# A change to a kernel

A Trainium2 kernel in raw Bass. Each change is traced through the code before it is run; then its result is given, and at the end why.

## The inputs

From the reference program:

~~~python
D_MODEL = 1024
BATCH = 1
SEQ = 512
DEPTH = 2
DEC_BATCH = 1
DEC_SEQ = 256
PAST_LEN = 128
GRID_W = 64
NORM_EPS = 1e-6
GLA_HEADS = 4
GLA_DK = 64
GLA_DV = 128
GLA_RANK = 16
GLA_GATE_NORM = 16.0
GLA_CHUNK = 64
FNET_GROUPS = 4
FNET_GW = 128
ATTN_HEADS = 8
KV_HEADS = 2
HEAD_DIM = 128
ROPE_THETA = 10000.0
Q_BLOCK = 128
FFN_HIDDEN = -(-8 * D_MODEL // (3 * 256)) * 256
AB_IN = 2 * GLA_HEADS * GLA_DK + 2 * GLA_HEADS * GLA_DV + 2 * GLA_RANK + FNET_GROUPS * FNET_GW
AB_OUT = GLA_HEADS * GLA_DV + FNET_GROUPS * FNET_GW
C_IN = (ATTN_HEADS + 2 * KV_HEADS) * HEAD_DIM
kernel_name = 'hybrid_gla_fnet_axial_gqa_encoder'
_drawn_inputs = setup_inputs
def setup_inputs(seed: int = 0) -> dict:
    key = jax.random.key(seed)
    ks = jax.random.split(key, 24)
    ne = (DEPTH + 1) // 2
    no = DEPTH // 2
    f32 = jnp.float32
    def nrm(k, shape, scale):
        return jax.random.normal(k, shape, f32) * scale
    def gain(k, shape):
        return 1.0 + 0.01 * jax.random.normal(k, shape, f32)
    return {
        'x_prompt': nrm(ks[0], (BATCH, SEQ, D_MODEL), 1.0),
        'x_sample': nrm(ks[1], (DEC_BATCH, DEC_SEQ, D_MODEL), 1.0),
        'ab_norm': gain(ks[2], (ne, D_MODEL)),
        'ab_w_in': nrm(ks[3], (ne, D_MODEL, AB_IN), D_MODEL ** -0.5),
        'gla_up_f': nrm(ks[4], (ne, GLA_RANK, GLA_HEADS * GLA_DK), GLA_RANK ** -0.5),
        'gla_bias_f': nrm(ks[5], (ne, GLA_HEADS * GLA_DK), 0.1),
        'gla_up_b': nrm(ks[6], (ne, GLA_RANK, GLA_HEADS * GLA_DK), GLA_RANK ** -0.5),
        'gla_bias_b': nrm(ks[7], (ne, GLA_HEADS * GLA_DK), 0.1),
        'gla_out_norm': gain(ks[8], (ne, GLA_DV)),
        'ab_w_out': nrm(ks[9], (ne, AB_OUT, D_MODEL), AB_OUT ** -0.5),
        'c_norm': gain(ks[10], (no, D_MODEL)),
        'c_w_in': nrm(ks[11], (no, D_MODEL, C_IN), D_MODEL ** -0.5),
        'c_q_norm': gain(ks[12], (no, HEAD_DIM)),
        'c_k_norm': gain(ks[13], (no, HEAD_DIM)),
        'c_w_out': nrm(ks[14], (no, ATTN_HEADS * HEAD_DIM, D_MODEL), (ATTN_HEADS * HEAD_DIM) ** -0.5),
        'ffn_norm': gain(ks[15], (DEPTH, D_MODEL)),
        'ffn_w_gate': nrm(ks[16], (DEPTH, D_MODEL, FFN_HIDDEN), D_MODEL ** -0.5),
        'ffn_w_up': nrm(ks[17], (DEPTH, D_MODEL, FFN_HIDDEN), D_MODEL ** -0.5),
        'ffn_w_down': nrm(ks[18], (DEPTH, FFN_HIDDEN, D_MODEL), FFN_HIDDEN ** -0.5),
    }
def setup_inputs(seed=0):
    import zlib
    import numpy as np
    out = dict(_drawn_inputs(seed))
    spreads = {}
    factors = {'ab_norm': 5.455,
     'gla_bias_f': 4.393,
     'gla_bias_b': 4.549,
     'gla_out_norm': 8.0,
     'c_norm': 8.0,
     'c_q_norm': 23.482,
     'c_k_norm': 8.0,
     'ffn_norm': 5.987}
    for name, (base, spread) in spreads.items():
        noise = np.random.default_rng([zlib.crc32(name.encode()), seed]).standard_normal(out[name].shape)
        drawn = base * np.exp(spread * noise) if base else spread * noise
        out[name] = __import__('jax').numpy.asarray(drawn.astype(out[name].dtype))
    for name, factor in factors.items():
        out[name] = (out[name] * factor).astype(out[name].dtype)
    return out
~~~

## The kernel

This version passes the check below. Parts that the changes do not touch are left out, as marked.

~~~python
from contextlib import ExitStack
import numpy as np
import concourse.bass as bass
import concourse.mybir as mybir
from concourse.alu_op_type import AluOpType as ALU
ACT = mybir.ActivationFunctionType
F32 = mybir.dt.float32
F32R = mybir.dt.float32r
AX = mybir.AxisListType
P = 128
D = 1024
KT = D // P
SEQ, DEC = 512, 256
TOK = SEQ + DEC
TT = TOK // P
HALF = TOK // 2
HT = TT // 2
EPS = 1e-6
HEADS, DK, DV, RANK, CHUNK = 4, 64, 128, 16, 64
NCH = TOK // CHUNK
GATE_NORM = 16.0
FG, FW = 4, 128
AH, KVH, HD = 8, 2, 128
# ... lines 24 to 29 left out
C_Q, C_K, C_V = 0, HEADS * DK, 2 * HEADS * DK
C_R = C_V + HEADS * DV
C_L = C_R + HEADS * DV
C_F = C_L + 2 * RANK
AB_UNITS = ([("l", 0, C_L)] + [("q", j, C_Q + P * j) for j in range(2)] + [("k", j, C_K + P * j) for j in range(2)]
            + [("v", j, C_V + P * j) for j in range(4)] + [("r", j, C_R + P * j) for j in range(4)]
            + [("f", j, C_F + P * j) for j in range(4)])
EARLY_UNITS, EARLY_KT = 3, AH - 3
C_UNITS = ([("k", j, (AH + j) * HD) for j in range(KVH)] + [("v", j, (AH + KVH + j) * HD) for j in range(KVH)]
           + [("q", j, j * HD) for j in range(AH)] + [("o", j, j * P) for j in range(EARLY_UNITS)])
QK = [(n, kind, j) for n, (kind, j, _) in enumerate(C_UNITS) if kind in "qk"]
# ... lines 41 to 47 left out
BASE, _n = {}, 0
for _name, _k in SEGMENTS:
    BASE[_name] = _n
    _n += _k
N_WEIGHTS = BASE["store"] - KT
FNET_END = BASE["ab_out"]
CHAIN = {"ab": 0, "o": 1, "ffn0": 1 + HEADS, "c": 2 + HEADS, "qk": 3 + HEADS, "ffn1": 3 + HEADS + len(QK)}
COL = {"ab": 0, "ffn0": KT, "c": 2 * KT, "ffn1": 3 * KT, "out": 4 * KT, "qn": 4 * KT + 1, "kn": 4 * KT + 2,
       "bias": 4 * KT + 3, "eps": 4 * KT + 7}
N_COL = 4 * KT + 8
SEQS = ((0, SEQ // CHUNK), (SEQ // CHUNK, NCH))
# ... lines 59 to 64 stand in the diff
    for _s, _len in ((0, SEQ), (SEQ, DEC)):
        for _q in range(_len // P):
            STEPS.append((len(ITEMS), _h, _s, _len, _q))
        ITEMS.append((_h, _s, _len))
        LAST_STEP.append(len(STEPS) - 1)
HEAD_STEPS = len(STEPS) // AH
# ... lines 71 to 73 left out
UNIT_OF = [n for n, _, _ in QK]
LAG = 3
for _n, (_kind, _j, _) in enumerate(C_UNITS):
# ... lines 77 to 100 left out
def reads(n):
    return n + 1 - max(0, min(n + 1, FNET_END) - BASE["fnet"])
def trunk_kernel(nc, x_prompt, x_sample, ab_w_in, ab_w_out, c_w_in, c_w_out, w_gate, w_up, w_down,
                 columns, up_pad, tables, rope, dft, y_prompt, y_sample):
    ctx = ExitStack()
    with ctx:
        place = [-(-nc.sbuf_base // 32) * 32]
        def at(name, shape, offset, dt=F32):
            return nc.alloc_sbuf_tensor_at(name, [P, *shape], dt, offset=offset)
        def fresh(nbytes):
            place[0] += -(-nbytes // 32) * 32
            return place[0] - -(-nbytes // 32) * 32
        KB3 = TOK * 4
        x = at("x", [KT, TOK], fresh(KT * KB3))
        A = fresh(2 * KT * KB3)
        B = fresh(2 * KT * KB3)
        Dreg = fresh(32768)
        Treg = fresh(6 * KB3)
        raw = at("w_raw", [2, KT, P], fresh(2 * SLOT * 4))
        whi = at("w_hi", [2, KT, P], fresh(2 * SLOT * 4), F32R)
        wlo = at("w_lo", [2, KT, P], fresh(2 * SLOT * 4), F32R)
        rstd = at("rstd", [2, HALF], fresh(KB3))
# ... lines 123 to 133 stand in the diff
        assert place[0] <= nc.sbuf_usable_end, (place[0], nc.sbuf_usable_end)
        ident, mask, rot = tab[:, 0, :], tab[:, 1:3, :], tab[:, 3, :]
        pairA = at("pair_a", [KT, 2, TOK], A, F32R)
        pairB = at("pair_b", [KT, 2, TOK], B, F32R)
        T = [at(f"t{j}", [TOK], Treg + j * KB3) for j in range(6)]
        x_tok = at("x_tok", [TT, D], B)
        y_tok = at("y_tok", [TT, D], A)
        gcum = at("gcum", [4, TOK], B)
        q_ab = at("q_ab", [2, TOK], B + 4 * KB3)
        k_ab = at("k_ab", [2, TOK], B + 6 * KB3)
        v_ab = at("v_ab", [TT, HEADS * DV], B + 8 * KB3)
        r_ab = at("r_ab", [4, TOK], B + 12 * KB3)
        f_ab = at("f_ab", [FG, TOK], Dreg)
        o_ab = at("o_ab", [HEADS, TOK], Dreg + 4 * KB3)
# ... lines 148 to 157 stand in the diff
        v_flat = [T[5], sumsq]
        ropes = at("ropes", [2, TOK], Dreg + 6 * KB3)
        probs = [T[5], sumsq, upw]
        probs = [probs[0][:, 0:SEQ], probs[1][:, 0:SEQ], probs[2][:, :, :].rearrange("p a b -> p (a b)")]
        probsT = [at("probs_t", [4, SEQ], Dreg + 8 * KB3),
                  at("sample_t", [11, TOK], Treg + 5 * KB3)[:, 0:11:10, SEQ:TOK]]
        unit_ps = ctx.enter_context(nc.psum_tensor("unit_ps", [P, 2, 2, 512], F32))
        misc_ps = ctx.enter_context(nc.psum_tensor("misc_ps", [P, 4, 512], F32))
        def ups(n):
            return unit_ps[:, n % 2, :, 0:HALF]
        def two(ap):
            return ap.rearrange("p (a b) -> p a b", a=2)
        def sem(name):
            return ctx.enter_context(nc.semaphore(name))
        x_landed = [sem(f"x_landed{j}") for j in range(2)]
        tables_landed = sem("tables_landed")
        rope_landed = sem("rope_landed")
        weights_landed = [sem(f"weights_landed{j}") for j in range(2)]
        hi_split, lo_split = sem("hi_split"), sem("lo_split")
        unit_done, unit_read = sem("unit_done"), sem("unit_read")
        h_hi, h_lo = sem("h_hi"), sem("h_lo")
        sq_ready, sq_summed, sum_zeroed = sem("sq_ready"), sem("sq_summed"), sem("sum_zeroed")
        colsum_done, root_done, inv_done = sem("colsum_done"), sem("root_done"), sem("inv_done")
        bc_done, bc_read = sem("bc_done"), sem("bc_read")
        const_ready = sem("const_ready")
        half_done, half_read, q_scaled = sem("half_done"), sem("half_read"), sem("q_scaled")
        reset_ready = sem("reset_ready")
        vT_done, vT_read = sem("vT_done"), sem("vT_read")
# ... lines 186 to 192 stand in the diff
        kv_done, kv_added, state_sum = sem("kv_done"), sem("kv_added"), sem("state_sum")
        att_done, att_masked = sem("att_done"), sem("att_masked")
        o_done, o_read = sem("o_done"), sem("o_read")
        osq_ready, o_gated = sem("osq_ready"), sem("o_gated")
        mixed_hi, mixed_lo = sem("mixed_hi"), sem("mixed_lo")
        f_hi, f_lo = sem("f_hi"), sem("f_lo")
        wave_done, wave_hi, wave_lo = sem("wave_done"), sem("wave_hi"), sem("wave_lo")
        y_done = sem("y_done")
        silu_done, prod_done, act_hi, act_lo = sem("silu_done"), sem("prod_done"), sem("act_hi"), sem("act_lo")
        qk_sq, qk_gain, rot_done, rot_read = sem("qk_sq"), sem("qk_gain"), sem("rot_done"), sem("rot_read")
        qk_cos, qk_sum, qk_hi, qk_lo = sem("qk_cos"), sem("qk_sum"), sem("qk_hi"), sem("qk_lo")
        s_done, s_max, s_neg, s_exp, s_inv, s_norm = (sem("s_done"), sem("s_max"), sem("s_neg"), sem("s_exp"),
                                                      sem("s_inv"), sem("s_norm"))
        pT_done, pT_read, pv_done, pv_hi, pv_lo = (sem("pT_done"), sem("pT_read"), sem("pv_done"), sem("pv_hi"),
                                                   sem("pv_lo"))
        y_stored = sem("y_stored")
# ... lines 209 to 214 stand in the diff
            else:
                eng.wait_ge(unit_done, BASE["fnet"] + 1)
        def token_product(eng, part, g):
            if g < FG - 1:
                eng.wait_ge(y_done, (FG - 1) * part + g + 1)
            else:
                eng.wait_ge(unit_done, BASE["fnet"] + 5 + part)
        block = ctx.enter_context(nc.Block())
        @block.sync
        def _(sp):
# ... lines 225 to 243 left out
            for layer in range(2):
                if layer:
# ... lines 246 to 250 left out
                    for n in range(KT):
                        first = EARLY_KT if n < EARLY_UNITS else 0
                        weights(BASE["c_out"] - KT + n, c_w_out[first * P:, n * P:(n + 1) * P], KT - first)
                first = 0
# ... lines 255 to 270 left out
        def _(pe):
# ... lines 272 to 287 left out
            def column_sums(g, squares):
                for m in range(TT):
                    last = pe.matmul(misc_ps[:, 0, 2 * m:2 * m + 2], squares[:, m * P:(m + 1) * P], ones[:, :],
                                     start=True, stop=True)
                last.then_inc(colsum_done, 1)
            def broadcast(g):
                pe.wait_ge(inv_done, g + 1)
                if g:
                    pe.wait_ge(bc_read, broadcasts(g) - 1)
                for m in range(TT):
                    last = pe.matmul(misc_ps[:, 1 + m // HT, (m % HT) * P:(m % HT + 1) * P],
                                     inv[:, g % 2, m:m + 1].to_broadcast([P, P]), ident, start=True, stop=True)
                last.then_inc(bc_done, 1)
            def trunk_norm(g, r):
                pe.wait_ge(sq_summed, KT * (r + 1))
                column_sums(g, sumsq)
                broadcast(g)
            pe.wait_ge(tables_landed, 48)
            pe.wait_ge(const_ready, 1)
            pe.wait_ge(x_landed[0], 16)
            pe.wait_ge(x_landed[1], 16)
            for n in range(KT):
                if n >= 2:
                    pe.wait_ge(unit_read, reads(n - 2))
                for m in range(TT):
# ... lines 313 to 318 stand in the diff
                if AB_UNITS[j - 1][0] == "v":
                    k = AB_UNITS[j - 1][1]
                    pe.wait_ge(unit_read, reads(n - 1))
                    if k == 0:
                        pe.wait_ge(z_read, 4)
                    elif k >= 2:
                        pe.wait_ge(vT_read, k - 1)
                    for m in range(TT):
                        last = pe.transpose(misc_ps[:, 2 * (k % 2) + m // HT, (m % HT) * P:(m % HT + 1) * P],
                                            T[1 + k % 2][:, m * P:(m + 1) * P], ident)
                    last.then_inc(vT_done, 1)
                if j == 0:
                    trunk_norm(CHAIN["ab"], 0)
                if j in (2, 3):
                    pe.wait_ge(unit_read, reads(BASE["ab"]))
                    pe.wait_ge(bc_read, 1)
                    for t in range(2):
                        dt = 2 * (j - 2) + t
                        if dt >= 2:
                            pe.wait_ge(z_read, dt - 1)
                        for h in range(2):
# ... lines 340 to 415 stand in the diff
            for j in range(4):
                n = BASE["fnet"] + 1 + j
                pe.wait_ge(lo_split, n - KT + 1)
                for g in range(FG):
                    for kk in range(2):
                        k = 2 * j + kk
                        part, m = k // 4, k % 4
                        last = product3(misc_ps[:, g, :], wave[:, 0, g, m, part * FW:(part + 1) * FW],
                                        wave[:, 1, g, m, part * FW:(part + 1) * FW],
# ... lines 425 to 481 left out
            def attention_scores(j):
                _, h, s0, ln, qt = STEPS[j]
# ... lines 484 to 487 left out
                kv = h // (AH // KVH)
# ... lines 489 to 501 left out
            def values(a):
                h, s0, ln = ITEMS[a]
                kv = h // (AH // KVH)
# ... lines 505 to 561 left out
            for j in range(KT):
                n = BASE["c_out"] + j
                first = EARLY_KT if j < EARLY_UNITS else 0
# ... lines 565 to 574 left out
        def _(act):
# ... lines 576 to 590 left out
            def finish(f, n_read, r, gain, pair, tile):
                if not isinstance(f, int) or f:
                    act.wait_ge(sq_summed, f)
                act.wait_ge(unit_read, n_read)
                act.activation(pair[:, tile, 0, :], x[:, tile, :], ACT.Copy,
                               scale=cols[:, bass.ds(COL[gain] + tile, 1)] if not isinstance(tile, int)
                               else cols[:, COL[gain] + tile:COL[gain] + tile + 1]).then_inc(h_hi, 1)
                act.activation(T[2][:, :], x[:, tile, :], ACT.Square).then_inc(sq_ready, 1)
            def root_of(g, width):
                act.wait_ge(colsum_done, g + 1)
                act.activation(root[:, g % 2, :], misc_ps[:, 0, 0:2 * TT:2], ACT.Sqrt, scale=1.0 / width,
                               bias=cols[:, COL["eps"]:COL["eps"] + 1]).then_inc(root_done, 1)
            def values_turned(turned, ps, out):
# ... lines 604 to 609 stand in the diff
            for f in range(KT):
                finish(f, reads(f), 0, "ab", pairA, f)
            root_of(CHAIN["ab"], D)
            for j, (kind, k, _) in enumerate(AB_UNITS):
                n = BASE["ab"] + j
                ahead(n)
                if AB_UNITS[j - 1][0] == "v":
                    k_last = AB_UNITS[j - 1][1]
                    values_turned(k_last + 1, misc_ps[:, 2 * (k_last % 2):2 * (k_last % 2) + 2, 0:HALF],
                                  v_ab[:, :, k_last * DV:(k_last + 1) * DV])
                if j in (2, 3):
                    for dt in (2 * (j - 2), 2 * (j - 2) + 1):
                        t = T[3 + dt % 2]
                        act.wait_ge(z_read, dt + 1)
                        if dt >= 2:
                            act.wait_ge(gate_ready, dt - 1)
                        act.activation(t[:, :], gcum[:, dt, :], ACT.Abs).then_inc(log_step, 1)
                        act.wait_ge(log_step, 2 * dt + 1)
# ... lines 628 to 676 stand in the diff
                               ACT.Copy).then_inc(wave_hi, 1)
                if i % HT == HT - 1 and g + 2 < FG:
                    group_hi(g + 2)
            for j in range(5):
                ahead(BASE["fnet"] + j)
            for part, (s0, ln) in enumerate(((0, SEQ), (SEQ, DEC))):
                if part:
                    ahead(BASE["fnet"] + 5)
                for g in range(FG):
                    token_product(act, part, g)
                    act.activation(pairB[:, HEADS + g, 0, s0:s0 + ln], misc_ps[:, g, 0:ln], ACT.Copy).then_inc(mixed_hi, 1)
# ... lines 688 to 723 left out
            def head_root(i):
# ... lines 725 to 728 left out
                act.activation(root[:, g % 2, :], misc_ps[:, bank, 0:2 * TT:2], ACT.Sqrt, scale=1.0 / HD,
                               bias=cols[:, COL["eps"]:COL["eps"] + 1]).then_inc(root_done, 1)
# ... lines 731 to 737 left out
            def exponentials(j):
                _, h, s0, ln, qt = STEPS[j]
# ... lines 740 to 742 left out
                act.activation(probs[j % 3][:, 0:ln], misc_ps[:, j % 2, 0:ln], ACT.Exp,
                               scale=q_scale[:, h, s0 // P + qt:s0 // P + qt + 1], bias=negmax[:, j % 2, 1:2],
                               accum_out=expsum[:, j % 2, 0:1]).then_inc(s_exp, 1)
            def flipped(j):
                a, _, _, ln, qt = STEPS[j]
# ... lines 748 to 780 left out
        def _(dve):
# ... lines 782 to 798 left out
            def inverse(g):
                dve.wait_ge(root_done, g + 1)
                if g >= 2:
                    dve.wait_ge(bc_done, broadcasts(g - 2))
                dve.reciprocal(inv[:, g % 2, :], root[:, g % 2, :]).then_inc(inv_done, 1)
# ... lines 804 to 824 left out
            for j, (kind, k, _) in enumerate(AB_UNITS):
# ... lines 826 to 840 left out
                if j in (2, 3):
                    d = j - 2
                    for dt in (2 * d, 2 * d + 1):
                        dve.wait_ge(z_done, dt + 1)
                        bank = 2 * (dt % 2)
                        dve.tensor_scalar(two(gcum[:, dt, :]), misc_ps[:, bank:bank + 2, 0:HALF],
                                          cols[:, COL["bias"] + dt:COL["bias"] + dt + 1], None, ALU.add).then_inc(z_read, 1)
                    for dt in (2 * d, 2 * d + 1):
                        dve.wait_ge(log_ready, dt + 1)
                        if dt:
                            dve.wait_ge(gate_summed, dt)
                        dve.scalar_tensor_tensor(T[5][:, :], gcum[:, dt, :], 0.0, T[3 + dt % 2][:, :], ALU.min,
                                                 ALU.subtract).then_inc(gate_ready, 1)
                        dve.wait_ge(gate_ready, dt + 1)
# ... lines 855 to 929 stand in the diff
                                  wave[:, 0, g, m:m + 2, :].bitcast(F32), ALU.subtract).then_inc(wave_lo, 1)
                if i % HT == HT - 1 and g + 2 < FG:
                    group_lo(g + 2)
            for j in range(5):
                ahead(BASE["fnet"] + j)
            for part, (s0, ln) in enumerate(((0, SEQ), (SEQ, DEC))):
                if part:
                    ahead(BASE["fnet"] + 5)
                for g in range(FG):
                    dve.wait_ge(mixed_hi, HEADS + FG * part + g + 1)
                    dve.tensor_tensor(pairB[:, HEADS + g, 1, s0:s0 + ln], misc_ps[:, g, 0:ln],
                                      pairB[:, HEADS + g, 0, s0:s0 + ln].bitcast(F32), ALU.subtract).then_inc(mixed_lo, 1)
            def out_projection(seg, r=None, gain=None, pair=None):
                n0 = BASE[seg]
                dve.wait_ge(unit_read, reads(n0 - 1))
                def add(n, slot, tile):
# ... lines 946 to 1015 left out
            def largest(j):
                _, h, s0, ln, qt = STEPS[j]
# ... lines 1018 to 1066 left out
        def _(pool):
            def sum_squares(f):
                pool.wait_ge(sq_ready, f + 1)
                pool.tensor_tensor(sumsq[:, :], sumsq[:, :], T[2][:, :], ALU.add).then_inc(sq_summed, 1)
            def squares(r, g_last):
                if g_last is not None:
                    pool.wait_ge(colsum_done, g_last + 1)
# ... lines 1074 to 1076 left out
                    for f in range(KT):
                        if f:
                            pool.wait_ge(sq_summed, f)
                        sum_squares(f)
                    return
                with pool.Fori(0, KT) as i:
# ... lines 1083 to 1098 stand in the diff
                    n0 = BASE[f"gate_up{layer}{c}"]
                    with pool.Fori(0, tiles) as i:
                        pool.wait_ge(silu_done, done + 1 + i)
                        pool.wait_ge(unit_read, reads(n0 + 1) + 2 * i)
                        pool.tensor_tensor(T[1][:, :], T[0][:, :], T[1][:, :], ALU.mult).then_inc(prod_done, 1)
                        pool.wait_ge(act_hi, done + 1 + i)
                        pool.tensor_tensor(pairB[:, i, 1, :], T[1][:, :], pairB[:, i, 0, :].bitcast(F32),
                                           ALU.subtract).then_inc(act_lo, 1)
# ... lines 1107 to 1127 left out
def _tables():
    ident = np.eye(P)
    i = np.arange(P)
    same = (i[:, None] // CHUNK) == (i[None, :] // CHUNK)
# ... lines 1132 to 1140 left out
def _rope():
# ... lines 1142 to 1145 left out
    for fn in (np.cos, np.sin):
        rows = []
# ... lines 1148 to 1159 left out
    both = (np.concatenate([c, -s]) / np.sqrt(SEQ * FW)).reshape(8, P, SEQ)
# ... lines 1161 to 1163 left out
    both = (np.concatenate([c, -s]) / np.sqrt(DEC * FW)).reshape(4, P, DEC)
    out[5] = np.concatenate(list(both), axis=1)
    return out.astype(np.float32)
def kernel(x_prompt, x_sample, ab_norm, ab_w_in, gla_up_f, gla_bias_f, gla_up_b, gla_bias_b, gla_out_norm, ab_w_out,
# ... lines 1168 to 1172 left out
    eps = np.full((P, 1), EPS, np.float32)
# ... lines 1174 to 1195 left out
~~~

## The check

Each version is built for the chip and then run in the instruction-level simulator with its race detector on. The run must end, and the outputs must be finite and agree with the reference within bounds. A version can fail by a data race, a semaphore race, a deadlock, NaN or inf, wrong values, a read of memory that it has not written, or a refusal by the build. The simulator fills memory that was never written with NaN and refuses most reads of bytes that still belong to an earlier tile. The race detector takes semaphore waits and drains, with what follows from them, as order. Queue order serves between TensorE's matmuls and transposes, except in the row-tile case below; on another engine it does not order a compute instruction's write after an earlier compute instruction's read, whatever the distance. It also counts as data races, when nothing orders them, two engines on one PSUM bank and 32-partition quadrant, reads included; two matmuls from different row tiles of one tiling mode into one bank and quadrant; and two Pool instructions in which different Q7 cores both read or both write the same 16 partitions, the cores being counted from each operand's start partition. A wait on an engine's compute instruction covers its earlier compute instructions. Most reads of SBUF or PSUM bytes last written under another tensor's name are refused, padding included.

## Change 1, to the kernel above

~~~diff
--- before.py
+++ after.py
@@ -59,6 +59,8 @@
 STATES = ([(c, c + 1, c == a) for a, b in SEQS for c in range(a, b - 1)],
           [(c, c - 1, c == b - 1) for a, b in SEQS for c in range(b - 1, a, -1)])
 NS = len(STATES[0])
+SIDE = ([("wave", i) for i in range(HT)] + [("head", 0), ("head", 1)] + [("wave", i) for i in range(HT, 2 * HT)]
+        + [("head", 2), ("head", 3)] + [("wave", i) for i in range(2 * HT, FG * HT)])
 FIRSTS = ({a for a, _ in SEQS}, {b - 1 for _, b in SEQS})
 STEPS, ITEMS, LAST_STEP = [], [], []
 for _h in range(AH):
@@ -123,11 +125,14 @@
         sumsq = at("sumsq", [TOK], fresh(KB3))
         tab = at("tab", [4, P], fresh(4 * P * 4))
         cols = at("cols", [N_COL], fresh(N_COL * 4))
-        upw = at("upw", [4, P], fresh(4 * P * 4))
+        upw_at = fresh(4 * P * 4)
+        upw = at("upw", [4, P], upw_at)
         ones = at("ones", [2], fresh(32))
         root = at("root", [2, TT], fresh(64))
         inv = at("inv", [2, TT], fresh(64))
         q_scale = at("q_scale", [AH, TT], fresh(AH * TT * 4))
+        root_o = at("root_o", [HEADS * TT], fresh(HEADS * TT * 4))
+        inv_o = at("inv_o", [HEADS * TT], fresh(HEADS * TT * 4))
         dec = at("dec", [4, NCH], fresh(4 * NCH * 4))
         negmax = at("negmax", [2, 2], fresh(32))
         expsum = at("expsum", [2, 2], fresh(32))
@@ -148,10 +153,14 @@
         reset = at("reset", [2, TOK], Dreg + 8 * KB3)
         ranks = T[0]
         qpad = at("qpad", [HEADS, TOK], A)
-        kin = at("kin", [2, TOK], A + 4 * KB3)
-        kintok = at("kintok", [2, TT, 2, P], A + 6 * KB3)
-        state = at("state", [NCH, 2, P], A + 10 * KB3)
-        fpair = at("fpair", [2, 2, TOK], Dreg + 4 * KB3, F32R)
+        kintok = at("kintok", [2, TT, 2, P], A + 4 * KB3)
+        state = at("state", [NCH, 2, P], A + 8 * KB3)
+        kin = at("kin", [2, TOK], Dreg + 8 * KB3)
+        probs_ab = T[0:3] + [at(f"masked{j}", [HEADS * P], A + 12 * KB3 + j * HEADS * P * 4) for j in range(3)]
+        o_sq = at("o_sq", [HEADS, TOK], A + 4 * KB3)
+        kv_sum = at("kv_sum", [2, P], upw_at)
+        decayed = [T[3], T[5]]
+        fpair = [at("fpair0", [2, TOK], Dreg + 8 * KB3, F32R), at("fpair1", [2, TOK], Treg, F32R)]
         wave = at("wave", [2, FG, TT, 2 * FW], A, F32R)
         kpair = at("kpair", [KVH, 2, TOK], Dreg, F32R)
         v_c = at("v_c", [TT, KVH * HD], Dreg + 4 * KB3)
@@ -186,7 +195,7 @@
         z_done, z_read, log_ready, log_step = sem("z_done"), sem("z_read"), sem("log_ready"), sem("log_step")
         gate_ready, gate_summed = sem("gate_ready"), sem("gate_summed")
         r_silu = sem("r_silu")
-        pad_zeroed = sem("pad_zeroed")
+        kintok_zeroed = sem("kintok_zeroed")
         exp_pos, exp_neg, decay_ready = sem("exp_pos"), sem("exp_neg"), sem("decay_ready")
         q_gated, k_gated = sem("q_gated"), sem("k_gated")
         kT_done, kT_read = sem("kT_done"), sem("kT_read")
@@ -209,6 +218,8 @@
         def flip_bank(j):
             return misc_ps[:, 2, :] if j % 2 == 0 else unit_ps[:, 1, 0, :]
         values_bank = unit_ps[:, 1, 1, :]
+        def keys_banks(t):
+            return misc_ps[:, 2 * t:2 * t + 2, :]
         def wave_product(eng, i):
             if i < FG * HT - 1:
                 eng.wait_ge(wave_done, i + 1)
@@ -313,6 +324,18 @@
                     last = pe.transpose(unit_ps[:, n % 2, m // HT, (m % HT) * P:(m % HT + 1) * P],
                                         x_tok[:, m, n * P:(n + 1) * P], ident)
                 last.then_inc(unit_done, 1)
+            def turn_keys(d, t):
+                pe.wait_ge(k_gated, 2 * d + t + 1)
+                if d == 0 and t == 0:
+                    pe.wait_ge(vT_read, HEADS)
+                elif d and t == 0:
+                    pe.wait_ge(state_sum, NS)
+                elif d:
+                    pe.wait_ge(att_masked, TT)
+                for m in range(TT):
+                    last = pe.transpose(keys_banks(t)[:, m // HT, (m % HT) * P:(m % HT + 1) * P],
+                                        kin[:, t, m * P:(m + 1) * P], ident)
+                last.then_inc(kT_done, 1)
             for j, (kind, _, _) in enumerate(AB_UNITS):
                 n = BASE["ab"] + j
                 linear(n, n % 2, pairA, KT, (h_lo, KT, reads(n - 2)))
@@ -340,76 +363,87 @@
                             last = pe.matmul(misc_ps[:, 2 * t + h, 0:HALF], upw[0:2 * RANK, dt, :],
                                              ranks[0:2 * RANK, h * HALF:(h + 1) * HALF], start=True, stop=True)
                         last.then_inc(z_done, 1)
+                if j >= len(AB_UNITS) - 2:
+                    turn_keys(0, j - len(AB_UNITS) + 2)
+            def keys_values(d, i):
+                c = STATES[d][i][0]
+                if i >= 2:
+                    pe.wait_ge(state_sum, NS * d + i - 1)
+                for t in range(2):
+                    for e in range(2):
+                        last = pe.matmul(misc_ps[e * DK:(e + 1) * DK, i % 2, t * P:(t + 1) * P],
+                                         kintok[:, t, c // 2, c % 2, e * DK:(e + 1) * DK],
+                                         v_ab[:, c // 2, (2 * t + e) * DV:(2 * t + e + 1) * DV],
+                                         start=True, stop=True)
+                last.then_inc(kv_done, 1)
+            def chunk_scores(d, m):
+                pe.wait_ge(q_gated, 2 * d + 2)
+                if m >= 2:
+                    pe.wait_ge(att_masked, TT * d + m - 1)
+                for h in range(HEADS):
+                    last = pe.matmul(misc_ps[:, 2 + m % 2, h * P:(h + 1) * P], kin[:, h // 2, m * P:(m + 1) * P],
+                                     qpad[:, h, m * P:(m + 1) * P], start=True, stop=True)
+                last.then_inc(att_done, 1)
+            def head_column_sums(m):
+                pe.wait_ge(osq_ready, m + 1)
+                for h in range(HEADS):
+                    at_column = 2 * (h * TT + m)
+                    last = pe.matmul(unit_ps[:, 1, 0, at_column:at_column + 2], o_sq[:, h, m * P:(m + 1) * P], ones[:, :],
+                                     start=True, stop=True)
+                if m == TT - 1:
+                    last.then_inc(colsum_done, HEADS)
             for d in range(2):
-                for t in range(2):
-                    dt = 2 * d + t
-                    pe.wait_ge(k_gated, dt + 1)
-                    if dt == 0:
-                        pe.wait_ge(vT_read, HEADS)
-                    elif t == 1:
-                        pe.wait_ge(kT_read, dt)
+                pe.wait_ge(kT_read, 2 * d + 2)
+                if d == 0:
+                    pe.wait_ge(kintok_zeroed, 2)
+                for i in range(NS):
+                    keys_values(d, i)
+                    if 0 <= i - 2 < TT:
+                        chunk_scores(d, i - 2)
+                pe.wait_ge(state_sum, NS * (d + 1))
+                for m in range(TT):
+                    pe.wait_ge(att_masked, TT * d + m + 1)
+                    if d or m >= 2:
+                        pe.wait_ge(o_read, TT * d + m - 1)
                     else:
-                        pe.wait_ge(state_sum, NS)
-                    for m in range(TT):
-                        last = pe.transpose(misc_ps[:, m // HT, (m % HT) * P:(m % HT + 1) * P],
-                                            kin[:, t, m * P:(m + 1) * P], ident)
-                    last.then_inc(kT_done, 1)
-                pe.wait_ge(kT_read, 2 * d + 2)
-                for i, (c, _, _) in enumerate(STATES[d]):
-                    if i >= 2:
-                        pe.wait_ge(state_sum, NS * d + i - 1)
-                    for t in range(2):
-                        for e in range(2):
-                            last = pe.matmul(misc_ps[e * DK:(e + 1) * DK, i % 2, t * P:(t + 1) * P],
-                                             kintok[:, t, c // 2, c % 2, e * DK:(e + 1) * DK],
-                                             v_ab[:, c // 2, (2 * t + e) * DV:(2 * t + e + 1) * DV],
-                                             start=True, stop=True)
-                    last.then_inc(kv_done, 1)
-                def scores(m):
-                    if d or m:
-                        pe.wait_ge(att_masked, TT * d + m)
-                    for h in range(HEADS):
-                        last = pe.matmul(misc_ps[:, 2, h * P:(h + 1) * P], kin[:, h // 2, m * P:(m + 1) * P],
-                                         qpad[:, h, m * P:(m + 1) * P], start=True, stop=True)
-                    last.then_inc(att_done, 1)
-                pe.wait_ge(q_gated, 2 * d + 2)
-                pe.wait_ge(state_sum, NS * (d + 1))
-                scores(0)
-                for m in range(TT):
-                    if m + 1 < TT:
-                        scores(m + 1)
-                    pe.wait_ge(att_masked, TT * d + m + 1)
-                    if d or m:
-                        pe.wait_ge(o_read, TT * d + m)
+                        pe.wait_ge(unit_read, reads(BASE["fnet"] - 1))
                     for h in range(HEADS):
                         inter = [c for c in (2 * m, 2 * m + 1) if c not in FIRSTS[d]]
-                        last = pe.matmul(misc_ps[:, 3, h * P:(h + 1) * P], v_ab[:, m, h * DV:(h + 1) * DV],
-                                         T[m % 2][:, h * P:(h + 1) * P], start=True, stop=not inter)
+                        last = pe.matmul(unit_ps[:, 0, m % 2, h * P:(h + 1) * P], v_ab[:, m, h * DV:(h + 1) * DV],
+                                         probs_ab[m][:, h * P:(h + 1) * P], start=True, stop=not inter)
                         for c in inter:
                             o = (c % 2) * CHUNK
-                            last = pe.matmul(misc_ps[:, 3, h * P + o:h * P + o + CHUNK], state[:, c, h // 2, :],
+                            last = pe.matmul(unit_ps[:, 0, m % 2, h * P + o:h * P + o + CHUNK], state[:, c, h // 2, :],
                                              qpad[:, h, c * CHUNK:(c + 1) * CHUNK], start=False, stop=c == inter[-1])
                     last.then_inc(o_done, 1)
-            for h in range(HEADS):
-                g = CHAIN["o"] + h
-                pe.wait_ge(osq_ready, h + 1)
-                if h:
-                    pe.wait_ge(root_done, g)
-                column_sums(g, T[2 + h % 2])
-                if h:
-                    broadcast(g - 1)
-            broadcast(CHAIN["o"] + HEADS - 1)
+                    if d == 0 and m in (2, 4):
+                        turn_keys(1, m // 2 - 1)
+                    if d and m:
+                        head_column_sums(m - 1)
+            head_column_sums(TT - 1)
             n = BASE["fnet"]
-            pe.wait_ge(lo_split, n - KT + 1)
-            pe.wait_ge(bc_read, CHAIN["o"] + HEADS)
-            for i in range(FG * HT):
+            for what, i in SIDE:
+                if what == "head":
+                    pe.wait_ge(inv_done, CHAIN["o"] + HEADS)
+                    if i >= 2:
+                        pe.wait_ge(bc_read, CHAIN["o"] + i - 1)
+                    else:
+                        pe.wait_ge(o_read, 2 * TT)
+                    for m in range(TT):
+                        last = pe.matmul(unit_ps[:, i % 2, m // HT, (m % HT) * P:(m % HT + 1) * P],
+                                         inv_o[:, i * TT + m:i * TT + m + 1].to_broadcast([P, P]), ident,
+                                         start=True, stop=True)
+                    last.then_inc(bc_done, 1)
+                    continue
                 g, b = i // HT, i % 4
+                if i == 0:
+                    pe.wait_ge(lo_split, n - KT + 1)
                 pe.wait_ge(f_lo, g + 1)
                 if i >= 4:
                     pe.wait_ge(wave_lo, i - 3)
                 for m in (2 * (i % HT), 2 * (i % HT) + 1):
                     last = product3(misc_ps[:, b, (m % 2) * 2 * FW:(m % 2 + 1) * 2 * FW],
-                                    fpair[:, g % 2, 0, m * P:(m + 1) * P], fpair[:, g % 2, 1, m * P:(m + 1) * P],
+                                    fpair[g % 2][:, 0, m * P:(m + 1) * P], fpair[g % 2][:, 1, m * P:(m + 1) * P],
                                     whi[:, n % 2, 0:2, :], wlo[:, n % 2, 0:2, :], True, True)
                 last.then_inc(unit_done if i == FG * HT - 1 else wave_done, 1)
             pe.wait_ge(wave_lo, FG * HT)
@@ -604,6 +638,25 @@
                 act.wait_ge(vT_done, turned)
                 act.activation(out.rearrange("p (a m) e -> p a m e", a=2), ps.rearrange("p a (m e) -> p a m e", m=HT),
                                ACT.Copy).then_inc(vT_read, 1)
+            def decays(dt):
+                d, t = divmod(dt, 2)
+                act.wait_ge(gate_summed, 4)
+                if d:
+                    act.wait_ge(q_gated, 2)
+                act.activation(decayed[t][:, :], gcum[:, dt, :], ACT.Exp, scale=1.0 / GATE_NORM).then_inc(exp_pos, 1)
+                if dt:
+                    act.wait_ge(k_gated, dt)
+                act.activation(T[4][:, :], gcum[:, dt, :], ACT.Exp, scale=-1.0 / GATE_NORM).then_inc(exp_neg, 1)
+                end = slice(CHUNK - 1, TOK, CHUNK) if d == 0 else slice(0, TOK, CHUNK)
+                act.activation(dec[:, dt, :], gcum[:, dt, end], ACT.Exp, scale=1.0 / GATE_NORM).then_inc(decay_ready, 1)
+            def keys_turned(d, t):
+                act.wait_ge(kT_done, 2 * d + t + 1)
+                for b in range(2):
+                    for e in range(2):
+                        rows = slice(e * CHUNK, (e + 1) * CHUNK)
+                        last = act.activation(kintok[rows, t, b * HT:(b + 1) * HT, e, :],
+                                              keys_banks(t)[rows, b, 0:HALF].rearrange("p (m k) -> p m k", m=HT), ACT.Copy)
+                last.then_inc(kT_read, 1)
             act.wait_ge(tables_landed, 48)
             split_hi(0)
             split_hi(1)
@@ -628,49 +681,44 @@
                         act.activation(t[:, :], t[:, :], ACT.Exp, scale=-1.0).then_inc(log_step, 1)
                         act.wait_ge(log_step, 2 * dt + 2)
                         act.activation(t[:, :], t[:, :], ACT.Ln, bias=1.0).then_inc(log_ready, 1)
+                if j in (len(AB_UNITS) - 4, len(AB_UNITS) - 3):
+                    decays(j - len(AB_UNITS) + 4)
                 if kind == "r":
                     act.wait_ge(unit_read, reads(n))
                     act.activation(r_ab[:, k, :], r_ab[:, k, :], ACT.Silu).then_inc(r_silu, 1)
-            act.wait_ge(pad_zeroed, 4)
-            for d in range(2):
-                for t in range(2):
-                    dt = 2 * d + t
-                    act.wait_ge(gate_summed, dt + 1)
-                    if dt:
-                        act.wait_ge(q_gated, dt)
-                    act.activation(T[3][:, :], gcum[:, dt, :], ACT.Exp, scale=1.0 / GATE_NORM).then_inc(exp_pos, 1)
-                    if dt:
-                        act.wait_ge(k_gated, dt)
-                    act.activation(T[4][:, :], gcum[:, dt, :], ACT.Exp, scale=-1.0 / GATE_NORM).then_inc(exp_neg, 1)
-                    end = slice(CHUNK - 1, TOK, CHUNK) if d == 0 else slice(0, TOK, CHUNK)
-                    act.activation(dec[:, dt, :], gcum[:, dt, end], ACT.Exp, scale=1.0 / GATE_NORM).then_inc(decay_ready, 1)
-                for t in range(2):
-                    act.wait_ge(kT_done, 2 * d + t + 1)
-                    for b in range(2):
-                        for e in range(2):
-                            rows = slice(e * CHUNK, (e + 1) * CHUNK)
-                            last = act.activation(kintok[rows, t, b * HT:(b + 1) * HT, e, :],
-                                                  misc_ps[rows, b, 0:HALF].rearrange("p (m k) -> p m k", m=HT), ACT.Copy)
-                    last.then_inc(kT_read, 1)
-            def head_squares(h):
-                act.wait_ge(o_read, 2 * TT)
-                if h >= 2:
-                    act.wait_ge(colsum_done, CHAIN["o"] + h - 1)
-                act.activation(T[2 + h % 2][:, :], o_ab[:, h, :], ACT.Square).then_inc(osq_ready, 1)
-                root_of(CHAIN["o"] + h, DV)
-            head_squares(0)
-            for h in range(HEADS):
-                if h + 1 < HEADS:
-                    head_squares(h + 1)
-                act.wait_ge(o_gated, h + 1)
-                act.activation(pairB[:, h, 0, :], T[4][:, :], ACT.Copy).then_inc(mixed_hi, 1)
             def group_hi(g):
                 if g >= 2:
                     act.wait_ge(wave_done, HT * (g - 1))
-                act.activation(fpair[:, g % 2, 0, :], f_ab[:, g, :], ACT.Copy).then_inc(f_hi, 1)
-            group_hi(0)
-            group_hi(1)
-            for i in range(FG * HT):
+                act.activation(fpair[g % 2][:, 0, :], f_ab[:, g, :], ACT.Copy).then_inc(f_hi, 1)
+            act.wait_ge(unit_done, BASE["fnet"])
+            for t in range(2):
+                keys_turned(0, t)
+            decays(2)
+            for m in range(TT):
+                act.wait_ge(o_done, m + 1)
+                act.activation(o_ab[:, :, m * P:(m + 1) * P], unit_ps[:, 0, m % 2, :].rearrange("p (h i) -> p h i", h=HEADS),
+                               ACT.Copy).then_inc(o_read, 1)
+                if m == 0:
+                    decays(3)
+                elif m in (3, 5):
+                    keys_turned(1, m // 2 - 1)
+            for m in range(TT):
+                if m == 1:
+                    act.wait_ge(att_done, 2 * TT)
+                    group_hi(0)
+                elif m == 3:
+                    act.wait_ge(o_done, TT + 2)
+                    group_hi(1)
+                act.wait_ge(o_read, TT + m + 1)
+                act.activation(o_sq[:, :, m * P:(m + 1) * P], o_ab[:, :, m * P:(m + 1) * P], ACT.Square).then_inc(osq_ready, 1)
+            act.wait_ge(colsum_done, CHAIN["o"] + HEADS)
+            act.activation(root_o[:, :], unit_ps[:, 1, 0, 0:2 * HEADS * TT:2], ACT.Sqrt, scale=1.0 / DV,
+                           bias=cols[:, COL["eps"]:COL["eps"] + 1]).then_inc(root_done, HEADS)
+            for what, i in SIDE:
+                if what == "head":
+                    act.wait_ge(bc_read, CHAIN["o"] + i + 1)
+                    act.activation(pairB[:, i, 0, :], T[3 + i % 2][:, :], ACT.Copy).then_inc(mixed_hi, 1)
+                    continue
                 g, m = i // HT, 2 * (i % HT)
                 wave_product(act, i)
                 act.activation(wave[:, 0, g, m:m + 2, :], misc_ps[:, i % 4, :].rearrange("p (m n) -> p m n", m=2),
@@ -855,75 +903,80 @@
                         step = 1 if d == 0 else -1
                         dve.tensor_tensor_scan(gcum[:, dt, ::step], reset[:, d, ::step], T[5][:, ::step], 0.0, ALU.mult,
                                                ALU.add).then_inc(gate_summed, 1)
-            added = 0
-            dve.wait_ge(pad_zeroed, 4)
-            for d in range(2):
-                for t in range(2):
-                    dt = 2 * d + t
-                    dve.wait_ge(exp_pos, dt + 1)
-                    if d:
-                        dve.wait_ge(o_done, TT)
-                    for e in range(2):
-                        rows = slice(e * DK, (e + 1) * DK)
-                        last = dve.tensor_tensor(qpad[rows, 2 * t + e, :], q_ab[rows, t, :], T[3][rows, :], ALU.mult)
-                    last.then_inc(q_gated, 1)
-                dve.wait_ge(decay_ready, 2 * d + 2)
-                for i, (c, nxt, first) in enumerate(STATES[d]):
-                    dve.wait_ge(kv_done, NS * d + i + 1)
-                    kv = misc_ps[:, i % 2, 0:2 * P].rearrange("p (t e) -> p t e", t=2)
-                    decay = dec[:, 2 * d:2 * d + 2, c].unsqueeze(2).to_broadcast([P, 2, P])
-                    if not first:
-                        dve.wait_ge(state_sum, NS * d + i)
-                        dve.tensor_tensor(T[5][:, 0:2 * P].rearrange("p (t e) -> p t e", t=2), kv, state[:, c, :, :],
-                                          ALU.add).then_inc(kv_added, 1)
-                        added += 1
-                        dve.wait_ge(kv_added, added)
-                        kv = T[5][:, 0:2 * P].rearrange("p (t e) -> p t e", t=2)
-                    dve.tensor_tensor(state[:, nxt, :, :], kv, decay, ALU.mult).then_inc(state_sum, 1)
-                def masked(m):
-                    dve.wait_ge(att_done, TT * d + m + 1)
-                    if d or m >= 2:
-                        dve.wait_ge(o_done, TT * d + m - 1 if m else TT * d)
-                    dve.tensor_tensor(T[m % 2][:, 0:HEADS * P].rearrange("p (h i) -> p h i", h=HEADS),
-                                      misc_ps[:, 2, :].rearrange("p (h i) -> p h i", h=HEADS),
-                                      mask[:, d, :].unsqueeze(1).to_broadcast([P, HEADS, P]), ALU.mult).then_inc(att_masked, 1)
-                masked(0)
-                for m in range(TT):
-                    if m + 1 < TT:
-                        masked(m + 1)
-                    dve.wait_ge(o_done, TT * d + m + 1)
-                    o = o_ab[:, :, m * P:(m + 1) * P]
-                    out = misc_ps[:, 3, :].rearrange("p (h i) -> p h i", h=HEADS)
-                    if d == 0:
-                        dve.tensor_copy(o, out).then_inc(o_read, 1)
-                    else:
-                        dve.wait_ge(o_read, TT)
-                        dve.tensor_tensor(o, out, o, ALU.add).then_inc(o_read, 1)
-            inverse(CHAIN["o"])
-            dve.wait_ge(r_silu, 4)
-            dve.wait_ge(o_read, 2 * TT)
-            for h in range(HEADS):
-                g = CHAIN["o"] + h
-                if h + 1 < HEADS:
-                    inverse(g + 1)
-                dve.wait_ge(bc_done, g + 1)
-                if h:
-                    dve.wait_ge(o_gated, h)
-                dve.tensor_tensor(two(T[5][:, :]), two(o_ab[:, h, :]), misc_ps[:, 1:3, 0:HALF], ALU.mult).then_inc(bc_read, 1)
-                dve.wait_ge(bc_read, g + 1)
-                if h:
-                    dve.wait_ge(mixed_lo, h)
-                dve.scalar_tensor_tensor(T[4][:, :], T[5][:, :], cols[:, COL["out"]:COL["out"] + 1], r_ab[:, h, :],
+            def queries(dt):
+                t = dt % 2
+                dve.wait_ge(exp_pos, dt + 1)
+                for e in range(2):
+                    rows = slice(e * DK, (e + 1) * DK)
+                    last = dve.tensor_tensor(qpad[rows, 2 * t + e, :], q_ab[rows, t, :], decayed[t][rows, :], ALU.mult)
+                last.then_inc(q_gated, 1)
+            def next_state(d, i):
+                c, nxt, first = STATES[d][i]
+                dve.wait_ge(kv_done, NS * d + i + 1)
+                kv = misc_ps[:, i % 2, 0:2 * P].rearrange("p (t e) -> p t e", t=2)
+                decay = dec[:, 2 * d:2 * d + 2, c].unsqueeze(2).to_broadcast([P, 2, P])
+                if not first:
+                    dve.wait_ge(state_sum, NS * d + i)
+                    dve.tensor_tensor(kv_sum[:, :, :], kv, state[:, c, :, :], ALU.add).then_inc(kv_added, 1)
+                    dve.wait_ge(kv_added, sum(not f for _, _, f in (STATES[0] + STATES[1])[0:NS * d + i + 1]))
+                    kv = kv_sum[:, :, :]
+                dve.tensor_tensor(state[:, nxt, :, :], kv, decay, ALU.mult).then_inc(state_sum, 1)
+            def masked(d, m):
+                dve.wait_ge(att_done, TT * d + m + 1)
+                dve.tensor_tensor(probs_ab[m][:, 0:HEADS * P].rearrange("p (h i) -> p h i", h=HEADS),
+                                  misc_ps[:, 2 + m % 2, :].rearrange("p (h i) -> p h i", h=HEADS),
+                                  mask[:, d, :].unsqueeze(1).to_broadcast([P, HEADS, P]), ALU.mult).then_inc(att_masked, 1)
+            def gate_output(m):
+                o = o_ab[:, :, m * P:(m + 1) * P]
+                dve.wait_ge(osq_ready, m + 1)
+                dve.scalar_tensor_tensor(o, o, cols[:, COL["out"]:COL["out"] + 1], r_ab[:, :, m * P:(m + 1) * P],
                                          ALU.mult, ALU.mult).then_inc(o_gated, 1)
-                dve.wait_ge(mixed_hi, h + 1)
-                dve.tensor_tensor(pairB[:, h, 1, :], T[4][:, :], pairB[:, h, 0, :].bitcast(F32), ALU.subtract).then_inc(mixed_lo, 1)
             def group_lo(g):
                 dve.wait_ge(f_hi, g + 1)
-                dve.tensor_tensor(fpair[:, g % 2, 1, :], f_ab[:, g, :], fpair[:, g % 2, 0, :].bitcast(F32),
+                dve.tensor_tensor(fpair[g % 2][:, 1, :], f_ab[:, g, :], fpair[g % 2][:, 0, :].bitcast(F32),
                                   ALU.subtract).then_inc(f_lo, 1)
-            group_lo(0)
-            group_lo(1)
-            for i in range(FG * HT):
+            for e in range(2):
+                dve.memset(qpad[e * DK:(e + 1) * DK, 1 - e:HEADS:2, :], 0.0)
+            for d in range(2):
+                if d:
+                    dve.wait_ge(o_done, TT)
+                dve.wait_ge(decay_ready, 2 * d + 2)
+                for i in range(NS):
+                    if d == 0 and i == 0:
+                        queries(0)
+                        queries(1)
+                    next_state(d, i)
+                    if d and i < 2:
+                        queries(2 + i)
+                    if 0 <= i - 2 < TT:
+                        masked(d, i - 2)
+            dve.wait_ge(r_silu, 4)
+            for m in range(TT):
+                o = o_ab[:, :, m * P:(m + 1) * P]
+                dve.wait_ge(o_done, TT + m + 1)
+                dve.wait_ge(o_read, TT)
+                dve.tensor_tensor(o, unit_ps[:, 0, m % 2, :].rearrange("p (h i) -> p h i", h=HEADS), o,
+                                  ALU.add).then_inc(o_read, 1)
+                if m:
+                    gate_output(m - 1)
+                if m in (2, 4):
+                    group_lo(m // 2 - 1)
+            gate_output(TT - 1)
+            dve.wait_ge(root_done, CHAIN["o"] + HEADS)
+            dve.reciprocal(inv_o[:, :], root_o[:, :]).then_inc(inv_done, HEADS)
+            dve.wait_ge(o_gated, TT)
+            for what, i in SIDE:
+                if what == "head":
+                    t = T[3 + i % 2]
+                    dve.wait_ge(bc_done, CHAIN["o"] + i + 1)
+                    if i >= 2:
+                        dve.wait_ge(mixed_lo, i - 1)
+                    dve.tensor_tensor(two(t[:, :]), two(o_ab[:, i, :]), unit_ps[:, i % 2, :, 0:HALF],
+                                      ALU.mult).then_inc(bc_read, 1)
+                    dve.wait_ge(mixed_hi, i + 1)
+                    dve.tensor_tensor(pairB[:, i, 1, :], t[:, :], pairB[:, i, 0, :].bitcast(F32),
+                                      ALU.subtract).then_inc(mixed_lo, 1)
+                    continue
                 g, m = i // HT, 2 * (i % HT)
                 dve.wait_ge(wave_hi, i + 1)
                 dve.tensor_tensor(wave[:, 1, g, m:m + 2, :], misc_ps[:, i % 4, :].rearrange("p (m n) -> p m n", m=2),
@@ -1083,16 +1136,21 @@
                     pool.wait_ge(sq_summed, KT * r + i)
                     sum_squares(KT * r + i)
             squares(0, None)
+            def keys(dt):
+                pool.wait_ge(exp_neg, dt + 1)
+                pool.tensor_tensor(kin[:, dt % 2, :], k_ab[:, dt % 2, :], T[4][:, :], ALU.mult).then_inc(k_gated, 1)
+            pool.wait_ge(gate_summed, 4)
+            keys(0)
+            keys(1)
             pool.wait_ge(unit_done, BASE["fnet"])
+            pool.wait_ge(k_gated, 2)
             for e in range(2):
-                rows = slice(e * DK, (e + 1) * DK)
-                pool.memset(qpad[rows, 1 - e:HEADS:2, :], 0.0).then_inc(pad_zeroed, 1)
-                pool.memset(kintok[rows, :, :, 1 - e, :], 0.0).then_inc(pad_zeroed, 1)
-            for dt in range(4):
-                pool.wait_ge(exp_neg, dt + 1)
-                if dt >= 2:
-                    pool.wait_ge(att_done, TT)
-                pool.tensor_tensor(kin[:, dt % 2, :], k_ab[:, dt % 2, :], T[4][:, :], ALU.mult).then_inc(k_gated, 1)
+                if e:
+                    pool.wait_ge(kintok_zeroed, 1)
+                pool.memset(kintok[e * CHUNK:(e + 1) * CHUNK, :, :, 1 - e, :], 0.0).then_inc(kintok_zeroed, 1)
+            pool.wait_ge(att_done, TT)
+            keys(2)
+            keys(3)
             def ffn(layer):
                 done = FT * layer
                 for c, tiles in enumerate(CHUNKS):
~~~

### Trace

1. The hunks in order.
   - `SIDE` lists 12 waves and 4 heads.
   - `upw_at`, `root_o` and `inv_o` are allocated.
   - `kin` and `fpair0` go to Dreg+8·KB3. `kintok` and `o_sq` go to A+4·KB3, `state` to A+8·KB3, `masked*` to A+12·KB3, `kv_sum` over `upw`, and `fpair1` over T[0:2].
   - `pad_zeroed` becomes `kintok_zeroed`, and `keys_banks` is added.
   - PE gets `turn_keys`, interleaved states and scores, outputs in `unit_ps` slot 0, column sums in `unit_ps[:,1,0]`, and head broadcasts in `unit_ps`.
   - ACT gets `decays`, `keys_turned`, the output copy, `o_sq` and one root.
   - DVE gets the `qpad` memset, queries, states, masks and `gate_output`.
   - Pool gets early `keys` and the `kintok` memsets.

2. Space. KB3 = 3072. With SLOT = KT·P = 1024, as the weight shapes suggest: 24576 + 98304 + 32768 + 18432 + 24576 + 3072 + 3072 + 2048 + 160 + 2048 + 32 + 64 + 64 + 192 = 209408. Adding 96 + 96 new bytes, `dec` 192, and 32 + 32 gives 209856. The Trainium skill's SBUF page leaves about 208 KiB = 212992. The margin is 3136 minus the base, and growth is 192. The Dreg tail 8·KB3 + 2·KB3 = 30720 fits 32768, and A+12·KB3+6144 = 14·KB3 fits 16·KB3.

3. `kin` shares bytes with `reset`. Could Pool overwrite it during a scan? Pool has `wait_ge(gate_summed, 4)`, which follows the last scan. Is `k_ab[1]` (unit j=4) written before `keys(1)`? ACT passes `unit_read, reads(n)` in the "r" units (j=9..12) before `decays` at j=13, and `exp_neg` carries this to Pool. T[3], T[4] and T[5] are free at `gate_summed` 4.

4. The DVE memset of `qpad` lies over `pairA` and no longer follows a visible `unit_done` wait. ACT's unit loop is printed almost whole and besides `ahead(n)` only turns values, computes gates and silus, and Pool evacuates nothing, so units are evacuated by DVE. Its evacuation of the last "f" unit needs unit_done 25 = BASE["fnet"], although that line is left out. Memset rows e, heads 1-e, are disjoint from the queries' 2t+e. PE's `q_gated` wait covers the memset.

5. `kintok`: ACT waits `unit_done, BASE["fnet"]`, and so does Pool. ACT writes rows e, block e; Pool writes block 1-e. Pool's cores count from the start partition, so the memset at 64 conflicts with `keys(1)` and with the first memset. `k_gated, 2` and `kintok_zeroed, 1` order both. `keys(2)` follows att_done 6, which PE gives after kintok_zeroed 2.

6. First turn. `keys_banks(0)` is misc 0,1 and `(1)` is misc 2,3. PE waits vT_read 4 at j=15, which ACT reaches at j=9. k_gated 1 depends on `decays(0)` at ACT j=13, so there is no cycle. kv and scores then wait kT_read 2.

7. State loop, NS = 7+3 = 10.
   - i=0: PE sends kv 0; DVE runs the queries and state 0.
   - i=4: kv waits state_sum 3. scores(2) in bank 2 waits att_masked 1, given by DVE after next_state(2).
   - i=9: only kv, waiting state_sum 8.
   - `kv_added` counts non-firsts (firsts are at i=0 and 7); it is 8 at the end of d=0, as the sum gives. Rewriting `kv_sum` is ordered by the `state_sum` wait, and `upw` was read before z_done 4.
   - `masked(0,0)` writes T[0] after att_done, long after PE read `ranks`.

8. Outputs d=0. m=0,1 wait unit_read 25; m=2 waits o_read 1; m=5 waits o_read 4. After m=2, `turn_keys(1,0)` waits k_gated 3 (`decays(2)`, issued before the o loop) and state_sum 10. After m=4, `turn_keys(1,1)` waits k_gated 4 (`decays(3)` after ACT's m=0) and att_masked 6. ACT turns at m=3 and m=5. Can ACT overwrite `kintok` while it is read? kT_done 3 covers PE's earlier kv matmuls. No cycle appears.

9. d=1. DVE waits o_done 6 before changing `state`, `qpad` or `probs_ab`. kv banks follow kT_read 4. PE i=2 waits state_sum 11 and q_gated 4, both produced by DVE in i=0,1. Output m=0 waits o_read 5, the last ACT read of bank 0; m=1 waits 6. DVE adds only after o_read 6, so its increments cannot mix with ACT's.

10. Norm. Is `o_sq` over `kintok` still being read? ACT's o_read 7 follows o_done 7, after all kv matmuls. Column 2·(h·6+m) reaches 46+1, and the root reads 0:48:2 in h·TT+m order, matching `inv_o`. `gate_output(m)` waits osq_ready m+1, so the square sees ungated o; the product o·gain·r·inv is the old value regrouped. PE m=1 needs osq_ready 1, from DVE's add of m=0, so this does not lock.

11. Increments of HEADS on `colsum_done`, `root_done` and `inv_done`: 1+4 = 5 matches CHAIN. The Trainium skill's overview lists increments of 1 for compute engines. The code gives `then_inc` a count, and no printed tool text refuses 4. This remains a small build risk.

12. `fpair0` over `kin`: ACT waits att_done 12. `fpair1` over T[0], T[1]: it waits o_done 8, after PE read probs 0 and 1. `group_hi(2)` waits wave_done 3. DVE `group_lo` at m=2 and m=4 uses f_hi given at ACT m=1 and m=3.

13. `SIDE`.
   - Head 0 writes `unit_ps` slot 0 after o_read 12. Head 1 overwrites the column-sum bank after inv_done 5, hence after the root's read.
   - Head 2 waits bc_read 2, head 3 waits 3.
   - T[3] reuse waits mixed_lo 1 after mixed_hi 1.
   - DVE's o_gated 6 wait precedes its reads of gated o.
   - Waves over `qpad`, `o_sq`, `state` and `masked` follow PE reads through wave_done.
   - Wave 4 waits wave_lo 1, wave 11 waits 8. DVE passes head 3 before wave_lo 7, so unit_done for the last wave also orders the `o_ab` reads before later Dreg users. `wave_lo, 12` covers the head reads of `unit_ps` before the out projection.

14. No data race, lock or stale read appears. The riskiest new access is the DVE memset of `qpad` over `pairA`, closed by the unit_done 25 that the last evacuation needs. The increment of 4 and the hidden rope load leave some doubt. The forecast is a pass.

Verdict before the run: it passes the check (chance of passing: 80 in 100).

### Result

The version passed the check.

## Why change 1 passed

A near version failed with a data race:

~~~text
RaceCondition: Serialization hazard (Pool instruction with Q7 core 4 writing SBUF partitions 64-79 then Pool instruction with Q7 core 0 writing SBUF partitions 64-79): the earlier instruction is Pool instruction #16 and engine Pool is only synchronized with Pool instructions through #15 when the current instruction issues; two Q7 cores both reading, or both writing, the same 16 SBUF partitions at the same time can corrupt data and hang the Pool engine (seen on trn2 hardware). Make the Pool engine wait for the earlier instruction's completion before it issues the current one.
Earlier instruction:
[cut]
~~~

From that version to this one:

~~~diff
--- before.py
+++ after.py
@@ -1144,5 +1144,8 @@
             keys(1)
             pool.wait_ge(unit_done, BASE["fnet"])
+            pool.wait_ge(k_gated, 2)
             for e in range(2):
+                if e:
+                    pool.wait_ge(kintok_zeroed, 1)
                 pool.memset(kintok[e * CHUNK:(e + 1) * CHUNK, :, :, 1 - e, :], 0.0).then_inc(kintok_zeroed, 1)
             pool.wait_ge(att_done, TT)
~~~

`keys(1)` is a full-height Pool write from partition 0, so Q7 core 4 writes partitions 64-79. The e = 1 `kintok` memset starts at partition 64, so core 0 writes those same partitions. Settled rule: cores are counted from the operand's start partition, and two different cores that both read or both write the same 16 partitions race when nothing orders them. The memory differs (`kin`, `kintok`), but the hazard goes by partition.

The near version's message describes exactly a core 4 write followed by a core 0 write. It names no lines, but the earlier one is likely `keys(1)`: the e = 0 memset covers only partitions 0-63. `pool.wait_ge(unit_done, BASE["fnet"])` does not cover `keys(1)`. PE issues the last projection unit before `turn_keys(0, 1)`, where it waits for `k_gated` 2. Only `keys(0)` is covered, through `turn_keys(0, 0)` and through ACT's `act.wait_ge(k_gated, dt)` before `exp_neg` 2. That fits "synchronized with Pool instructions through #15", with `keys(1)` as #16.

`pool.wait_ge(k_gated, 2)` closes it. By the check's rule that a wait on an engine's compute instruction covers its earlier compute instructions, `pool.wait_ge(kintok_zeroed, 1)` before the e = 1 memset covers `keys(1)` too, so the run does not tell the two waits apart. Later, `pool.wait_ge(att_done, TT)` keeps `keys(2)` behind the e = 1 memset, because PE waits for `kintok_zeroed` 2 first.

The trace in hindsight. The forecast was right. Step 5 decided it, finding the partition-64 memset against `keys(1)` and the `k_gated` wait. Its words "conflicts with `keys(1)` and with the first memset" are half false: the first memset writes partitions 0-63 and the second 64-127, so they share none. `kintok_zeroed, 1` is not needed between the two memsets; it helps only because it also covers the earlier `keys(1)`.

The other counts hold: 209856 bytes under the assumed `SLOT`, ten states, eight sums added per direction, CHAIN total 5. Step 2 guessed `SLOT`; step 4 inferred DVE's evacuation waits from left-out lines. The result settles, for the build and simulator, step 11's doubt about increments of `HEADS` and step 14's about the hidden rope load; the chip was not run.

To carry over. When a Pool write starting at partition 64 is placed after a full-height Pool write, map Q7 cores from each operand's start partition and require a wait or an explicit drain that covers the earlier instruction itself, even if the buffers differ. A PE semaphore incremented before PE waits on that Pool result, directly or through another engine's wait, does not cover it.
